# A change to a kernel

A Trainium2 kernel in raw Bass. Each change is traced through the code before it is run; then its result is given, and at the end why.

## The inputs

From the reference program:

~~~python
D_MODEL = 1024
BATCH = 1
SEQ = 256
DEPTH = 2
HEAD_DIM = 64
BLOCK = 128
EPS = 1e-6
DIL_PAIRS = ((128, 1), (512, 4), (2048, 16))
DIL_SLOTS = 6
A_HEADS = 18
A_WIDTH = A_HEADS * HEAD_DIM
A_OUT = DIL_SLOTS * HEAD_DIM
SSD_INNER = 2 * D_MODEL
SSD_HEADDIM = 64
SSD_HEADS = SSD_INNER // SSD_HEADDIM
SSD_GROUPS = 8
SSD_HPG = SSD_HEADS // SSD_GROUPS
SSD_STATE = 128
SSD_CONV = 4
SSD_CHUNK = 128
SSD_CONV_DIM = SSD_INNER + 2 * SSD_GROUPS * SSD_STATE
SB_HEADS = 18
SB_WIDTH = SB_HEADS * HEAD_DIM
N_BRANCHES = 3
IN_SPLITS = (A_WIDTH, A_WIDTH, A_WIDTH, SB_WIDTH, SB_WIDTH, SB_WIDTH,
             SSD_INNER, SSD_CONV_DIM, SSD_HEADS, N_BRANCHES * D_MODEL)
IN_WIDTH = 3 * A_WIDTH + 3 * SB_WIDTH + SSD_INNER + SSD_CONV_DIM + SSD_HEADS + N_BRANCHES * D_MODEL
PEER_HEADS = 8
PEER_NKEYS = 128
PEER_EXPERTS = PEER_NKEYS * PEER_NKEYS
PEER_DKEY = 128
PEER_TOPK = 16
PEER_TOKEN_BLOCK = 128
kernel_name = 'hybrid_dilated_ssd_stickbreak_peer'
def setup_inputs(seed: int = 0) -> dict:
    key = jax.random.key(seed)
    ks = jax.random.split(key, 20)
    def nrm(k, shape, scale):
        return jax.random.normal(k, shape, jnp.float32) * scale
    dt0 = jnp.exp(jax.random.uniform(ks[5], (DEPTH, SSD_HEADS), jnp.float32)
                  * (math.log(0.1) - math.log(0.001)) + math.log(0.001))
    return {
        'x': nrm(ks[0], (BATCH, SEQ, D_MODEL), 1.0),
        'norm_mix_g': 1.0 + nrm(ks[1], (DEPTH, D_MODEL), 0.02),
        'w_in': nrm(ks[2], (DEPTH, D_MODEL, IN_WIDTH), D_MODEL ** -0.5),
        'conv_w': nrm(ks[3], (DEPTH, SSD_CONV, SSD_CONV_DIM), SSD_CONV ** -0.5),
        'conv_b': nrm(ks[4], (DEPTH, SSD_CONV_DIM), 0.02),
        'dt_bias': dt0 + jnp.log(-jnp.expm1(-dt0)),
        'a_log': jnp.log(jax.random.uniform(ks[6], (DEPTH, SSD_HEADS), jnp.float32, 1.0, 16.0)),
        'd_skip': 1.0 + nrm(ks[7], (DEPTH, SSD_HEADS), 0.02),
        'ssd_norm_g': 1.0 + nrm(ks[8], (DEPTH, SSD_INNER), 0.02),
        'w_branch_a': nrm(ks[9], (DEPTH, A_OUT, D_MODEL), A_OUT ** -0.5),
        'w_branch_b': nrm(ks[10], (DEPTH, SSD_INNER, D_MODEL), SSD_INNER ** -0.5),
        'w_branch_c': nrm(ks[11], (DEPTH, SB_WIDTH, D_MODEL), SB_WIDTH ** -0.5),
        'w_out': nrm(ks[12], (DEPTH, D_MODEL, D_MODEL), D_MODEL ** -0.5),
        'norm_ffn_g': 1.0 + nrm(ks[13], (DEPTH, D_MODEL), 0.02),
        'peer_w_query': nrm(ks[14], (DEPTH, D_MODEL, PEER_HEADS * 2 * PEER_DKEY), D_MODEL ** -0.5),
        'peer_sub_keys': nrm(ks[15], (DEPTH, PEER_HEADS, 2, PEER_NKEYS, PEER_DKEY), PEER_DKEY ** -0.5),
        'peer_down': nrm(ks[16], (DEPTH, PEER_EXPERTS, D_MODEL), D_MODEL ** -0.5),
        'peer_up': nrm(ks[17], (DEPTH, PEER_EXPERTS, D_MODEL), PEER_HEADS ** -0.5),
        'final_norm_g': 1.0 + nrm(ks[18], (D_MODEL,), 0.02),
    }
def setup_inputs(seed=0):
    import zlib
    import numpy as np
    out = dict(_drawn_inputs(seed))
    spreads = {}
    factors = {}
    for name, (base, spread) in spreads.items():
        noise = np.random.default_rng([zlib.crc32(name.encode()), seed]).standard_normal(out[name].shape)
        drawn = base * np.exp(spread * noise) if base else spread * noise
        out[name] = jnp.asarray(drawn.astype(out[name].dtype))
    for name, factor in factors.items():
        out[name] = (out[name] * factor).astype(out[name].dtype)
    return out
~~~

## The kernel

This version passes the check below. Parts that the changes do not touch are left out, as marked.

~~~python
from contextlib import ExitStack
import numpy as np
import concourse.bass as bass
from concourse import mybir
F32 = mybir.dt.float32
F32R = mybir.dt.float32r
BF16 = mybir.dt.bfloat16
U32 = mybir.dt.uint32
ALU = mybir.AluOpType
ACT = mybir.ActivationFunctionType
AX = mybir.AxisListType
P = 128
LAYERS, SEQ, D = 2, 256, 1024
TT = SEQ // P
KD = D // P
HD = 64
A_HEADS, A_SLOTS, A_GROUPS = 18, 6, 3
DILATION = (1, 4, 16)
A_W, C_W, A_OUT = A_HEADS * HD, 18 * HD, A_SLOTS * HD
C_HEADS = 18
SSD_IN, GROUPS, HPG, NSTATE = 2048, 8, 4, 128
SSD_H = GROUPS * HPG
CONV = SSD_IN + 2 * GROUPS * NSTATE
KEYS, TOPK, RH = 128, 16, 8
EPS = 1e-6
NEG = -3.0e38
RING = 4
CW = 512
V_CH, QK_CH, X_CH, Z_CH, G_CH = 5, 9, 8, 4, 6
C_V, C_QK = 0, V_CH
C_X = C_QK + QK_CH
C_Z = C_X + X_CH
C_G = C_Z + Z_CH
CHUNKS = C_G + G_CH
U_C = 4 * CHUNKS
U_B = U_C + 2 * (C_W + A_OUT) // (2 * P)
U_O = U_B + 2 * SSD_IN // (2 * P)
U_Q = U_O + KD
U_K = (U_Q + 8, U_Q + 17)
FIRST = KEYS // 2
U_E = U_K[1] + 1
U_U = U_E + FIRST
U_S = U_U + FIRST
UNITS = U_E + 2 * KEYS
LOW_POOL = U_K[0]
LOW_MIXED = (U_U + FIRST // 2 + RING) // RING * RING
AHEAD, GATE_EXP = 32, 28
HOT = 4
BANK_TOKENS = CW // FIRST
BATCHES, GROUPS_OF_ROUTES = SEQ // HOT, SEQ // BANK_TOKENS
assert GROUPS_OF_ROUTES == FIRST - AHEAD == FIRST // 2 and BANK_TOKENS == 2 * HOT
V_COLS = 2 * A_W + SSD_H
def chunk_of_stream(c):
    return 4 * c if c < CHUNKS else U_Q + 4 * (c - CHUNKS) + (c >= CHUNKS + 2)
def slot_units(slot):
    return len(range(slot, UNITS, RING))
# ... lines 57 to 64 stand in the diff
        order[a0 + 4 + 4 * j].append(("a_mix", j))
    for j in range(A_SLOTS):
        order[a0 + 4 * j].append(("a_score", j))
    c0 = a0 + 4 * A_SLOTS + 1
    for p in range(C_HEADS // 2):
        order[c0 + 2 + 4 * p].append(("c_sum", p))
        order[c0 + 4 + 4 * p].append(("c_mix", p))
    for p in range(C_HEADS // 2):
        order[c0 + 4 * p].append(("c_score", p))
# ... lines 74 to 90 stand in the diff
    order[U_O + 1].append(("turn_merged", 1))
    order[U_K[0]].append(("key_scores", 0))
    for i in range(4):
        order[U_K[0] + 2 + 2 * i].append(("top_keys", i))
# ... lines 95 to 100 stand in the diff
        def at(name, shape, offset, dtype=F32):
            return nc.alloc_sbuf_tensor_at(name, [P, *shape], dtype, offset=base + 4 * offset)
        fence = ctx.enter_context(nc.sbuf_tensor("fence", [P, 53200], F32))
# ... lines 104 to 107 left out
        w_hi = at("w_hi", [RING, 1024], 10240, F32R)
        w_lo = at("w_lo", [RING, 1024], 14336, F32R)
# ... lines 110 to 118 left out
        xt = at("xt", [32, SEQ], ar + 13888)
# ... lines 120 to 161 left out
        q_hi = at("q_hi", [16, SEQ], ar + 16384, F32R)
        q_lo = at("q_lo", [16, SEQ], ar + 16384 + 4096, F32R)
        sc = at("sc", [TT, 16, KEYS], ar)
# ... lines 165 to 172 left out
        pick = at("pick", [3, TT, RH, TOPK], tk + 3072)
# ... lines 174 to 189 left out
        pp = ctx.enter_context(nc.psum_tensor("pp", [P, 4, 512], F32))
        pm = ctx.enter_context(nc.psum_tensor("pm", [P, 4, 512], F32))
        class Signal:
            def __init__(self, name, per_layer, start=0):
                self.sem = ctx.enter_context(nc.semaphore(name))
                self.per, self.start = per_layer, start
            def at(self, l, n):
                return l * self.per + (n + self.start)
        sg_raw = [Signal(f"raw_landed{s}", 16 * slot_units(s)) for s in range(RING)]
        sg_hi = Signal("high_ready", UNITS, 1)
        sg_lo = [Signal(f"low_ready{s}", slot_units(s), 1) for s in range(RING)]
        sg_used = Signal("unit_used", UNITS, 1)
        sg_sq, sg_root, sg_rstd, sg_xn = (Signal(n, 4) for n in ("squares", "roots", "rstd_ready", "xn_ready"))
        sg_turn, sg_hh, sg_hl = Signal("xn_turned", 16), Signal("h_high", 32), Signal("h_low", 32)
        sg_ev, sg_cv, sg_xs, sg_ql = Signal("chunk_out", 28), Signal("conv_step", 128), Signal("conv_silu", 4), Signal("query_low", 4)
        sg_dt, sg_dta, sg_dtp = Signal("dt_vector", 4), Signal("dt_scalar", 5), Signal("dt_sums", 1)
        sg_as, sg_ab, sg_am, sg_ae, sg_ar = Signal("a_scores", 18), Signal("a_biased", 18), Signal("a_max", 6), Signal("a_exp", 6), Signal("a_scaled", 12)
        sg_at, sg_ap, sg_apv, sg_ay = Signal("a_turned", 18), Signal("a_turned_out", 18), Signal("a_mixed", 6), Signal("a_out", 6)
        sg_cz, sg_cl, sg_csp, sg_cc = Signal("c_scores", 18), Signal("c_log", 54), Signal("c_softplus", 18), Signal("c_summed", 18)
        sg_cw, sg_cpv, sg_cy = Signal("c_weights", 18), Signal("c_mixed", 9), Signal("c_out", 9)
        sg_sr, sg_s1, sg_sgm, sg_se, sg_sb = Signal("s_steps", 16), Signal("s_turned", 16), Signal("s_segments", 16), Signal("s_decay", 16), Signal("s_bt_out", 8)
        sg_sc, sg_sx, sg_sm, sg_s2, sg_st, sg_sd = Signal("s_cb_out", 16), Signal("s_inputs", 16), Signal("s_masked", 16), Signal("s_products", 16), Signal("s_state_out", 8), Signal("s_sum", 48)
        sg_yh, sg_yl = Signal("y_high", 3), Signal("y_low", 3)
        sg_bq, sg_br, sg_bt, sg_bh, sg_bl = Signal("b_squares", 3), Signal("b_rstd", 1), Signal("b_turned", 16), Signal("b_high", 16), Signal("b_low", 16)
# ... lines 214 to 220 stand in the diff
        sg_hot, sg_rt, sg_free = Signal("one_hots", 2 * BATCHES), Signal("routes", 2 * BATCHES, 2), Signal("route_banks_free", 2 * GROUPS_OF_ROUTES, 2)
        sg_ge, sg_gl = Signal("gelu", KEYS), Signal("weighted", 3 * FIRST)
        sg_wm, sg_gh, sg_gw = Signal("hidden_weighted", FIRST // 4), Signal("hidden_high", FIRST), Signal("hidden_low", FIRST)
# ... lines 224 to 227 left out
        sg_mix = Signal("mix_constants", 48)
        s_fin = ctx.enter_context(nc.semaphore("final_step"))
        s_fina = ctx.enter_context(nc.semaphore("final_scalar"))
        s_out = ctx.enter_context(nc.semaphore("out_stored"))
        s_fg = ctx.enter_context(nc.semaphore("final_g_landed"))
        def merges(n):
            return (2, 6, 8, 12, 16, 20)[n]
        def final_of(n):
            return 6 * (n // 2) + (2 if n % 2 == 0 else 6)
        def a_head(j, g):
            h = g * A_SLOTS + j
            return h // 2, HD * (h % 2), HD * h
        def down_v(j):
            return 0 if j == 0 else 2 * j - 1
        def up_v(j):
# ... lines 243 to 245 left out
        def _(sp):
# ... lines 247 to 250 left out
            with sp.Fori(0, LAYERS) as l:
# ... lines 252 to 254 left out
                with sp.Fori(1, UNITS // RING) as i:
# ... lines 256 to 265 left out
        def _(pool):
            pool.wait_ge(s_x, 16)
            with pool.Fori(0, LAYERS) as l:
# ... lines 269 to 273 left out
                def low(s, hi_count):
                    pool.wait_ge(sg_hi.sem, sg_hi.at(l, hi_count))
                    pool.tensor_tensor(w_lo[:, s, :], raw[:, s, :], w_hi[:, s, :].bitcast(F32), ALU.subtract).then_inc(sg_lo[s].sem, 1)
# ... lines 277 to 294 left out
        def _(pe):
            pe.sem_inc(sg_used.sem, sg_used.start)
            pe.sem_inc(sg_rt.sem, sg_rt.start)
            pe.wait_ge(s_init, INIT)
            with pe.Fori(0, LAYERS) as l:
                def wait(sig, n):
                    pe.wait_ge(sig.sem, sig.at(l, n))
                def transpose(dst, src):
                    return pe.transpose(dst, src, ident[0:src.shape[0], 0:src.shape[0]])
                def unit_ready(u):
                    wait(sg_lo[u % RING], u // RING + 1)
                def chunk_unit_fm(c, q, rhs_hi, rhs_lo):
# ... lines 307 to 309 left out
                    for s in range(2):
                        for m in range(4):
                            dst = pp[:, 2 * pair + m // 2, SEQ * (m % 2):SEQ * (m % 2 + 1)]
                            col = slice(CW * s + P * m, CW * s + P * (m + 1))
# ... lines 314 to 318 left out
                    last.then_inc(sg_used.sem, 1)
                def chunk_unit_tm(c, q):
# ... lines 321 to 323 left out
                    for s in range(2):
                        k = 2 * q + s
                        col = slice(CW * s, CW * (s + 1))
                        for t in range(TT):
                            tok = slice(P * t, P * (t + 1))
                            dst = pp[:, 2 * pair + t, :]
# ... lines 330 to 332 left out
                    last.then_inc(sg_used.sem, 1)
                def pair_free(c):
# ... lines 335 to 345 left out
                    else:
                        wait(sg_ql, b - CHUNKS + 1)
                def half_slab(u, s, k, lhs_hi, lhs_lo, pair, tiles=range(TT), start=False, stop=False):
                    col = slice(CW * s, CW * (s + 1))
                    for t in tiles:
                        tok = slice(P * t, P * (t + 1))
                        dst = pp[:, 2 * pair + t, :]
# ... lines 353 to 364 left out
                def dt_sums(_n):
                    wait(sg_mix, 48)
                    wait(sg_dt, 3)
                    pe.matmul(pm[:, 3, 0:SSD_H], lower, da[:, 1, :], start=True, stop=True)
                    pe.matmul(pm[:, 3, SSD_H:2 * SSD_H], upper, da[:, 0, :], start=True, stop=True).then_inc(sg_dtp.sem, 1)
                def a_score(j):
                    wait(sg_ev, C_QK + 5)
                    for g in range(A_GROUPS):
# ... lines 373 to 376 left out
                        tile, part, _ = a_head(j, g)
# ... lines 378 to 381 left out
                def a_turn(j):
# ... lines 383 to 387 left out
                def a_mix(j):
# ... lines 389 to 393 left out
                    part = HD * (j % 2)
                    dst = pm[part:part + HD, 3, :]
                    for g in range(A_GROUPS):
                        _, _, col = a_head(j, g)
# ... lines 398 to 400 left out
                def c_score(p):
# ... lines 402 to 419 left out
                def c_mix(p):
# ... lines 421 to 423 left out
                    for i in range(2):
                        dst = pm[HD * i:HD * (i + 1), 2, :]
                        col = A_W + HD * (2 * p + i)
# ... lines 427 to 429 left out
                def ssd(n):
                    if n < 2 * GROUPS:
                        g, t = n // 2, n % 2
                        tok = slice(P * t, P * (t + 1))
                        wait(sg_xs, 4)
# ... lines 435 to 454 left out
                    if n >= 1:
# ... lines 456 to 471 left out
                        else:
                            last = pe.matmul(pm[:, 3, 256:512], xt[:, 24 + g, P:SEQ], s_state[:].rearrange("p h d -> p (h d)"), start=True, stop=True)
# ... lines 474 to 481 left out
                def turn_merged(h):
                    wait(sg_mt, merges(4 + h))
                    wait(sg_bl, 16)
                    for b in (2 * h, 2 * h + 1):
                        for k in (2 * b, 2 * b + 1):
# ... lines 487 to 493 stand in the diff
                    for name, arg in ORDER[u]:
                        if name in steps:
                            steps[name](arg)
                turn_x(0, 0)
                turn_x(0, 1)
                for c in range(CHUNKS):
                    pair_free(c)
                    for q in range(4):
                        if c == 0:
                            wait(sg_hl, 8 + 2 * q + 2)
                        if C_QK <= c < C_Z:
# ... lines 505 to 511 left out
                for u in range(U_C, U_B):
                    half, q = divmod(u - U_C, slabs // 2)
# ... lines 514 to 530 left out
                    last.then_inc(sg_used.sem, 1)
                    between(u)
                for u in range(U_B, U_O):
# ... lines 534 to 541 left out
                    last.then_inc(sg_used.sem, 1)
# ... lines 543 to 551 left out
                for u in range(U_O, U_O + 4):
                    if (u - U_O) % 2 == 0:
                        wait(sg_mt, merges(4 + (u - U_O) // 2))
                    out_unit(u, range(TT)).then_inc(sg_used.sem, 1)
# ... lines 556 to 558 left out
                last.then_inc(sg_t0.sem, 1)
                for u in range(U_O + 4, U_Q):
                    out_unit(u, [1]).then_inc(sg_used.sem, 1)
                    if u == U_Q - 2:
                        turn_x(1, 0)
                turn_x(1, 1)
# ... lines 565 to 581 stand in the diff
                        if c == CHUNKS:
                            wait(sg_hl, 24 + 2 * q + 2)
                        chunk_unit_fm(c, q, h_hi, h_lo)
                        between(chunk_of_stream(c) + q)
                    if c % 2 == 1:
                        key_scores((c - CHUNKS) // 2, pm if c == CHUNKS + 1 else pp)
                def down(slot, turn, bank, midway=None):
                    pe.wait_ge(sg_lo[slot].sem, sg_lo[slot].at(l, turn))
                    for k in range(KD):
                        if midway and k == KD // 2:
                            midway()
                        col = slice(P * k, P * (k + 1))
                        wh, wl = w_hi[:, slot, col], w_lo[:, slot, col]
                        dst = pm[:, bank, 0:SEQ]
                        pe.matmul(dst, wh, h_hi[:, k, :], start=(k == 0), stop=False)
                        pe.matmul(dst, wh, h_lo[:, k, :], start=False, stop=False)
                        last = pe.matmul(dst, wl, h_hi[:, k, :], start=False, stop=(k == KD - 1))
                    last.then_inc(sg_used.sem, 1)
                def up_tile(slot, t, lhs_hi, lhs_lo, stop=False):
                    tok = slice(P * t, P * (t + 1))
                    for half in range(2):
                        col = slice(CW * half, CW * (half + 1))
                        dst = pp[:, 2 * t + half, :]
                        pe.matmul(dst, lhs_hi[:, tok], w_hi[:, slot, col], start=False, stop=False, skip_group_check=True)
                        pe.matmul(dst, lhs_hi[:, tok], w_lo[:, slot, col], start=False, stop=False, skip_group_check=True)
                        last = pe.matmul(dst, lhs_lo[:, tok], w_hi[:, slot, col], start=False, stop=stop, skip_group_check=True)
                    return last
                def up(slot, turn, lhs_hi, lhs_lo, midway=None):
# ... lines 610 to 614 left out
                    last.then_inc(sg_used.sem, 1)
                def routes(half, n, bank, b):
                    if b == 0:
                        pe.wait_ge(sg_free.sem, sg_free.at(l, n + (GROUPS_OF_ROUTES * half - 1)))
                    pe.wait_ge(sg_hot.sem, sg_hot.at(l, 2 * n + (BATCHES * half + b + 1)))
                    for r in range(HOT):
                        c = FIRST * (HOT * b + r)
# ... lines 622 to 633 stand in the diff
                last.then_inc(sg_xj.sem, 1)
# ... lines 635 to 648 stand in the diff
                    for r in range(RING):
                        n = RING * i + (r - AHEAD)
                        routes(0, n, r % 2, 0)
                        first_down(i, r, midway=lambda: routes(0, n, r % 2, 1))
                def first_up(i, r, midway=None):
                    pe.wait_ge(sg_gw.sem, sg_gw.at(l, RING * i + (r + 1)))
                    up((U_U + r) % RING, i + ((U_U + r) // RING + 1), g_hi[:, r % 2, :], g_lo[:, r % 2, :], midway=midway)
                with pe.Fori(0, FIRST // RING // 2) as i:
                    for r in range(RING):
                        first_up(i, r)
                with pe.Fori(FIRST // RING // 2, FIRST // RING) as i:
                    for r in range(RING):
                        n = RING * i + (r - FIRST // 2)
                        routes(1, n, r % 2, 0)
                        first_up(i, r, midway=lambda: routes(1, n, r % 2, 1))
                def other_down(i, v, j, bank):
                    pe.wait_ge(sg_ge.sem, sg_ge.at(l, j + (FIRST - 1)))
# ... lines 666 to 676 left out
                for t in range(TT):
                    for j in (FIRST - 2, FIRST - 1):
# ... lines 679 to 683 left out
                        if t == 1:
                            last.then_inc(sg_used.sem, 1)
# ... lines 686 to 688 left out
        def _(act):
# ... lines 690 to 693 left out
            with act.Fori(0, LAYERS) as l:
                def wait(sig, n):
                    act.wait_ge(sig.sem, sig.at(l, n))
                def high(u):
                    act.wait_ge(sg_raw[u % RING].sem, sg_raw[u % RING].at(l, 16 * (u // RING + 1)))
                    wait(sg_used, max(u - RING + 1, 0))
                    act.activation(w_hi[:, u % RING, :], raw[:, u % RING, :], ACT.Copy).then_inc(sg_hi.sem, 1)
# ... lines 701 to 712 left out
                def norm(n):
                    first = 0 if n == 0 else U_Q
# ... lines 715 to 723 left out
                def evacuate(c):
                    if C_X <= c < C_Z:
                        return
                    wait(sg_used, chunk_of_stream(c) + 4)
                    pair = 2 * (c % 2)
                    for b in range(2):
                        src = pp[:, pair + b, :]
                        if c < C_QK:
                            w = min(CW, V_COLS - CW * c)
                            last = act.activation(v[:, b, CW * c:CW * c + w], src[:, 0:w], ACT.Copy)
                        elif c < C_X:
                            first = 4 * (c - C_QK) + 2 * b
                            for m in (0, 1):
                                is_q = (first + m) // 9 % 2 == 0
                                last = act.activation(qk[:, first + m, :], src[:, SEQ * m:SEQ * (m + 1)], ACT.Copy,
                                                      scale=HD ** -0.5 if is_q else 1.0)
                        elif c < C_G:
                            last = act.activation(z[:, b, CW * (c - C_Z):CW * (c - C_Z + 1)], src, ACT.Silu)
                        elif c < CHUNKS:
                            last = act.activation(gates[:, b, CW * (c - C_G):CW * (c - C_G + 1)], src, ACT.Sigmoid)
                        else:
                            tile = 4 * (c - CHUNKS) + 2 * b
# ... lines 746 to 755 stand in the diff
                    wait(sg_dt, 1)
                    act.activation(dtt[:], dt[:], ACT.Abs).then_inc(sg_dta.sem, 1)
                    wait(sg_dta, 2)
# ... lines 759 to 764 stand in the diff
                    wait(sg_am, j + 1)
                    act.activation(a_p[:, :, 0:P], a_p[:, :, 0:P], ACT.Exp, bias=stat[:, 4:5], accum_out=stat[:, 6:7])
                    act.activation(a_p[:, :, P:3 * P], a_p[:, :, P:3 * P], ACT.Exp, bias=stat[:, 5:6], accum_out=stat[:, 7:8]).then_inc(sg_ae.sem, 1)
                def a_turn(j):
                    if j >= 1:
                        wait(sg_apv, j)
                    for g in range(A_GROUPS):
                        wait(sg_at, 3 * j + g + 1)
                        act.activation(a_pt[:, g, :], pm[:, g, 0:384], ACT.Copy).then_inc(sg_ap.sem, 1)
                def a_mix(j):
                    wait(sg_apv, j + 1)
                    row = slice(HD * (j % 2), HD * (j % 2) + HD)
                    act.activation(yt[row, j // 2, :], pm[row, 3, 0:SEQ], ACT.Copy).then_inc(sg_ay.sem, 1)
                def c_score(p):
# ... lines 779 to 798 left out
                def ssd(n):
                    if n < 2 * GROUPS:
                        t = n % 2
                        if t == 0:
# ... lines 803 to 805 left out
                            act.activation(s_bt[:], pm[:, 0, 384:512], ACT.Copy).then_inc(sg_sb.sem, 1)
# ... lines 807 to 810 left out
                    if n >= 1 and (n - 1) % 2 == 0:
                        wait(sg_s2, n)
                        act.activation(s_state[:].rearrange("p h d -> p (h d)"), pm[:, 3, 256:512], ACT.Copy).then_inc(sg_st.sem, 1)
                def split_y(i):
# ... lines 815 to 818 left out
                    act.activation(yt_hi[:, 4 * i:4 * i + 4, :], yt[:, 4 * i:4 * i + 4, :], ACT.Copy).then_inc(sg_yh.sem, 1)
                def ssd_norm(_n):
# ... lines 821 to 825 left out
                def turn_b(k):
                    wait(sg_bt, k + 1)
                    act.activation(yb_hi[:, k, :], pm[:, k % 4, 0:SEQ], ACT.Copy,
                                   scale=fmp[:, bass.ds(l, 1), 176 + k]).then_inc(sg_bh.sem, 1)
                def turn_merged(h):
                    for k in range(4 * h, 4 * h + 4):
                        wait(sg_mtt, k // 2 + 1)
# ... lines 833 to 851 stand in the diff
                def expert_high(v, i=0):
                    slot = v % RING
                    act.wait_ge(sg_raw[slot].sem, sg_raw[slot].at(l, i * 16 + 16 * (v // RING + 1)))
                    act.wait_ge(sg_used.sem, sg_used.at(l, RING * i + (v - RING + 1)))
                    act.activation(w_hi[:, slot, :], raw[:, slot, :], ACT.Copy).then_inc(sg_hi.sem, 1)
                def first_down(i, r):
                    act.wait_ge(sg_used.sem, sg_used.at(l, RING * i + (U_E + r + 1)))
                    act.activation(hid[:, bass.ds(RING * i + r, 1), :].rearrange("p o t -> p (o t)"), pm[:, r % 2, 0:SEQ], ACT.Gelu).then_inc(sg_ge.sem, 1)
                    expert_high(U_E + r + RING, i)
                def routes(half, n, bank):
                    act.wait_ge(sg_rt.sem, sg_rt.at(l, 2 * n + (BATCHES * half + 2)))
                    act.activation(route[:, :, bass.ds(BANK_TOKENS * n, BANK_TOKENS)], pm[:, 2 + bank, :].rearrange("p (t j) -> p j t", j=FIRST), ACT.Copy).then_inc(sg_free.sem, 1)
                with act.Fori(0, GATE_EXP // RING) as i:
                    for r in range(RING):
                        first_down(i, r)
                wait(sg_tk, n_tk - 12 - 4)
                act.activation(pick[:, 2], pick[:, 2], ACT.Exp).then_inc(sg_gx.sem, 1)
                with act.Fori(GATE_EXP // RING, AHEAD // RING) as i:
                    for r in range(RING):
                        first_down(i, r)
                with act.Fori(AHEAD // RING, FIRST // RING) as i:
                    for r in range(RING):
                        routes(0, RING * i + (r - AHEAD), r % 2)
                        first_down(i, r)
                def hidden_high(i, r):
# ... lines 877 to 885 stand in the diff
                    for r in range(RING):
# ... lines 887 to 894 stand in the diff
                def gelu(i, v, buf):
                    act.wait_ge(sg_used.sem, sg_used.at(l, RING * i + (U_S + v + 1)))
                    act.activation(g_act[:, buf, :], pm[:, buf, 0:SEQ], ACT.Gelu).then_inc(sg_ge.sem, 1)
# ... lines 898 to 902 left out
                with act.Fori(1, FIRST // 2 - 1) as i:
# ... lines 904 to 917 left out
        def _(dve):
# ... lines 919 to 925 left out
            with dve.Fori(0, LAYERS) as l:
                def wait(sig, n):
                    dve.wait_ge(sig.sem, sig.at(l, n))
                def low(u):
                    wait(sg_hi, u + 1)
                    dve.tensor_tensor(w_lo[:, u % RING, :], raw[:, u % RING, :], w_hi[:, u % RING, :].bitcast(F32), ALU.subtract).then_inc(sg_lo[u % RING].sem, 1)
# ... lines 932 to 941 left out
                def add_x(n, t):
                    if t == 0:
                        wait(sg_t0, n + 1)
                    else:
                        wait(sg_used, U_Q if n == 0 else UNITS)
                    if n == 0:
                        for half in range(2):
                            part = x[:, t, CW * half:CW * (half + 1)]
                            last = dve.tensor_tensor(part, part, pp[:, 2 * half + t, :], ALU.add)
                        last.then_inc(sg_xa.sem, 1)
                    else:
                        dve.tensor_copy(x[:, t, :], pp[:, 2 * t:2 * t + 2, :].rearrange("p a n -> p (a n)")).then_inc(sg_xa.sem, 1)
                def norm(n):
                    first = 0 if n == 0 else U_Q
# ... lines 956 to 969 left out
                def evacuate(c):
                    if c >= CHUNKS:
                        wait(sg_ev, c - X_CH + 1)
                        for b in range(2):
                            tile = 4 * (c - CHUNKS) + 2 * b
                            last = dve.tensor_tensor(q_lo[:, tile:tile + 2, :].rearrange("p a t -> p (a t)"), pp[:, 2 * (c % 2) + b, :],
                                                     q_hi[:, tile:tile + 2, :].rearrange("p a t -> p (a t)").bitcast(F32), ALU.subtract)
                        last.then_inc(sg_ql.sem, 1)
                    if not C_X <= c < C_Z:
                        return
                    wait(sg_used, 4 * c + 4)
                    for tap in range(4):
                        for m in range(4):
                            ch = 4 * (c - C_X) + m
                            src = pp[:, 2 * (c % 2) + m // 2, SEQ * (m % 2):SEQ * (m % 2 + 1)]
                            wk = fmp[:, bass.ds(l, 1), 16 + 4 * ch + 3 - tap]
                            if tap == 0:
                                ins = dve.tensor_scalar(xt[:, ch, :], src, wk, fmp[:, bass.ds(l, 1), 144 + ch], ALU.mult, ALU.add)
                            else:
                                wait(sg_cv, 16 * (c - C_X) + 4 * (tap - 1) + m + 1)
                                ins = dve.scalar_tensor_tensor(xt[:, ch, tap:SEQ], src[:, 0:SEQ - tap], wk, xt[:, ch, tap:SEQ], ALU.mult, ALU.add)
                            ins.then_inc(sg_cv.sem, 1)
                def dt_vector(_n):
                    wait(sg_ev, V_CH)
                    wait(sg_mix, 48)
                    dve.tensor_tensor(dt[:], v[:, :, 2 * A_W:V_COLS], rows[:, 0:32].unsqueeze(1).broadcast_to([P, TT, SSD_H]), ALU.add).then_inc(sg_dt.sem, 1)
                    wait(sg_dta, 4)
# ... lines 997 to 1002 stand in the diff
                    for g in range(A_GROUPS):
                        wait(sg_as, 3 * j + g + 1)
                        if j >= 1 and g == 0:
# ... lines 1006 to 1015 left out
                def c_score(p):
# ... lines 1017 to 1019 left out
                def c_mix(p):
# ... lines 1021 to 1032 left out
                def ssd(n):
# ... lines 1034 to 1078 left out
                def merge(n):
# ... lines 1080 to 1084 left out
                    elif branch == 0:
                        wait(sg_used, U_C + (6, 12)[half])
                    else:
                        wait(sg_used, U_B + 8 * half + 8)
# ... lines 1089 to 1092 left out
                    part = slice(CW * half, CW * (half + 1))
                    for t in range(TT):
                        gate = gates[:, t, D * branch + CW * half:D * branch + CW * (half + 1)]
                        dst = merged[:, t, part] if branch == 2 else mtmp[:, t, :]
# ... lines 1097 to 1101 left out
                    if branch != 2:
                        for t in range(TT):
                            wait(sg_mt, merges(n - 1) + 1 + t)
                            dve.tensor_tensor(merged[:, t, part], merged[:, t, part], mtmp[:, t, :], ALU.add).then_inc(sg_mt.sem, 1)
                def ssd_norm(_n):
# ... lines 1107 to 1117 left out
                def after(n):
                    dve.wait_ge(sg_tk.sem, sg_tk.at(l, n))
                    dve.sem_inc(s_apart)
                def step(ins):
                    made[0] += 1
                    ins.then_inc(sg_tk.sem, 1)
                    return made[0]
                def top16(rows_of_four):
                    firsts = [step(dve.max(val[:, 0:8], values)) for values, _, val, _ in rows_of_four]
                    seconds = []
                    for i, (values, scratch, val, _) in enumerate(rows_of_four):
                        if i % 2 == 0:
                            after(firsts[i + 1])
                        seconds.append(step(dve.match_replace(scratch, val[:, 0:8], values, NEG)))
                    thirds = []
                    for i, (_, scratch, val, _) in enumerate(rows_of_four):
                        if i % 2 == 0:
                            after(seconds[i + 1])
                        thirds.append(step(dve.max(val[:, 8:16], scratch)))
                    for values, _, val, idx in rows_of_four:
                        step(dve.max_index(idx[:, 0:8], val[:, 0:8], values))
                    after(thirds[-1])
# ... lines 1140 to 1159 stand in the diff
                for i in range(4, 8):
                    top_keys(i)
                after(made[0])
# ... lines 1163 to 1177 left out
                pg = pick[:, 2].rearrange("p t h k -> p (t h) k")
# ... lines 1179 to 1202 left out
                wait(sg_ix, 1)
# ... lines 1204 to 1206 left out
                for part in range(3):
                    wait(sg_ixe, 1 if part == 0 else 3 + 2 * part)
                    dve.tensor_copy(gate_p[:, part, :], gate_t[:, part, :]).then_inc(sg_ixe.sem, 1)
                    if part < 2:
                        wait(sg_ixe, 4 + 2 * part)
                        dve.tensor_tensor(gate_t[:, part + 1, :], gate_t[:, part, :], gate_p[:, part, :], ALU.subtract).then_inc(sg_ixe.sem, 1)
# ... lines 1213 to 1215 left out
                def one_hots(half, n, buf):
                    dve.wait_ge(sg_rt.sem, sg_rt.at(l, n + (BATCHES * half - 1)))
                    tok = bass.ds(HOT * n, HOT)
# ... lines 1219 to 1222 left out
                    dve.tensor_tensor(hot_e[:, buf], ks.unsqueeze(1).broadcast_to([P, HOT, FIRST]), each(place_t[:, 1, tok], FIRST), ALU.is_equal).then_inc(sg_hc.sem, 1)
                    dve.tensor_tensor(hot_r[:, buf], iota_b[:].unsqueeze(1).broadcast_to([P, HOT, KEYS]), each(place_t[:, 0, tok], KEYS), ALU.is_equal)
                    dve.wait_ge(sg_hc.sem, sg_hc.at(l, n + (BATCHES * half + 1)))
                    dve.tensor_tensor(hot_c[:, buf], hot_e[:, buf].unsqueeze(1).broadcast_to(cols), gate_p[:, :, tok].unsqueeze(3).broadcast_to(cols), ALU.mult).then_inc(sg_hot.sem, 1)
                with dve.Fori(0, BATCHES // 4) as i:
                    for r in range(4):
# ... lines 1229 to 1234 stand in the diff
                    dve.wait_ge(sg_gh.sem, sg_gh.at(l, RING * i + (r + 1)))
# ... lines 1236 to 1242 stand in the diff
                        if r % 2 == 0:
                            weigh_four(2 * i + r // 2)
                        hidden_low(i, r)
                with dve.Fori(FIRST // RING // 2, FIRST // RING) as i:
# ... lines 1247 to 1249 left out
                def weigh(j, buf):
                    dve.wait_ge(sg_ge.sem, sg_ge.at(l, j + (FIRST + 1)))
# ... lines 1252 to 1257 left out
                def expert_low(v, i=0):
                    s = v % RING
                    dve.wait_ge(sg_hi.sem, sg_hi.at(l, RING * i + (v + 1)))
                    dve.tensor_tensor(w_lo[:, s, :], raw[:, s, :], w_hi[:, s, :].bitcast(F32), ALU.subtract).then_inc(sg_lo[s].sem, 1)
# ... lines 1262 to 1323 left out
        for t0, s0 in ((0, 0), (P, 0), (P, P)):
# ... lines 1325 to 1331 left out
def kernel(x, norm_mix_g, w_in, conv_w, conv_b, dt_bias, a_log, d_skip, ssd_norm_g, w_branch_a, w_branch_b,
# ... lines 1333 to 1359 left out
    args = [nc.dram_tensor(n, a.shape, mybir.dt.from_np(a.dtype), kind="ExternalInput").ap() for n, a in arrays.items()]
    args.append(nc.dram_tensor("trunk_out", (SEQ, D), F32, kind="ExternalOutput").ap())
# ... lines 1362 to 1364 left out
~~~

## The check

Each version is built for the chip and then run in the instruction-level simulator with its race detector on. The run must end, and the outputs must be finite and agree with the reference within bounds. A version can fail by a data race, a semaphore race, a deadlock, NaN or inf, wrong values, a read of memory that it has not written, or a refusal by the build. The simulator fills memory that was never written with NaN and refuses most reads of bytes that still belong to an earlier tile.

## Change 1, to the kernel above

~~~diff
--- before.py
+++ after.py
@@ -57,8 +57,9 @@
 def make_order():
     order = {u: [] for u in range(UNITS)}
     for c in range(CHUNKS + 4):
-        order[chunk_of_stream(c) + 3].append(("evacuate", c))
+        order[chunk_of_stream(c) + 3].append(("evacuate" if c < CHUNKS else "query_out", c))
     order[23].append(("dt", 0))
+    order[26].append(("dt_sums", 0))
     a0 = 4 * (C_QK + 5) + 1
     for j in range(A_SLOTS):
         order[a0 + 2 + 4 * j].append(("a_turn", j))
@@ -74,17 +75,17 @@
     s0 = 4 * C_G
     assert c0 + 4 * (C_HEADS // 2) < s0
     for n in range(2 * GROUPS):
-        order[s0 + 2 * n].append(("ssd", n))
-    order[s0 + 4 * GROUPS].append(("ssd", 2 * GROUPS))
+        order[s0 + 1 + 2 * n].append(("ssd", n))
+    order[s0 + 1 + 4 * GROUPS].append(("ssd", 2 * GROUPS))
     for i in range(3):
         order[s0 + 1 + 2 * i].append(("split_y", i))
     order[U_C + 4].append(("merge", 0))
     order[U_C + 5].append(("merge", 1))
     order[U_C + 10].append(("merge", 2))
     order[U_C + 11].append(("merge", 3))
-    order[U_C + 9].append(("ssd_norm", 0))
     for k in range(16):
         order[U_C + 10 + k // 2].append(("turn_b", k))
+    order[U_B + 5].append(("ssd_norm", 0))
     order[U_B + 7].append(("merge", 4))
     order[U_B + 9].append(("turn_merged", 0))
     order[U_B + 15].append(("merge", 5))
@@ -95,6 +96,7 @@
     order[U_K[1]].append(("key_scores", 1))
     return order
 ORDER = make_order()
+URGENT = ("merge", "query_out")
 def build_trunk(nc, x_in, stream, fm_params, row_params, mix_f32, mix_bf16, ident_in, iota_in, final_g, out):
     with ExitStack() as ctx:
         base = 16512
@@ -214,7 +216,7 @@
         sg_cd, sg_mt = Signal("c_half_done", 2), Signal("merge_step", 20)
         sg_mtt, sg_mh, sg_ml, sg_xa = Signal("merged_turned", 4), Signal("merged_high", 8), Signal("merged_low", 8), Signal("x_added", 4, 2)
         sg_t0 = Signal("first_tile_summed", 2)
-        sg_kv = Signal("key_scores_out", 4)
+        sg_kh, sg_kv = Signal("half_the_key_scores", 2), Signal("key_scores_out", 8)
         n_tk = 5 * 32 + 1 + 2 * (1 + 5 * 8) + 3 + 12 + 4
         sg_tk, sg_gx, sg_ix, sg_ixe = Signal("retrieval_step", n_tk), Signal("gate_exp", 1), Signal("picks_turned", 1), Signal("picks_out", 8)
         sg_xj, sg_hc = Signal("x_joined", 1), Signal("hot_columns", 2 * BATCHES)
@@ -487,7 +489,7 @@
                             for t in range(TT):
                                 last = transpose(pm[:, b, SEQ * (k % 2) + P * t:SEQ * (k % 2) + P * (t + 1)], merged[:, t, P * k:P * (k + 1)])
                         last.then_inc(sg_mtt.sem, 1)
-                steps = {"dt": dt_sums, "a_score": a_score, "a_turn": a_turn, "a_mix": a_mix,
+                steps = {"dt_sums": dt_sums, "a_score": a_score, "a_turn": a_turn, "a_mix": a_mix,
                          "c_score": c_score, "c_sum": c_sum, "c_mix": c_mix, "ssd": ssd, "turn_b": turn_b,
                          "turn_merged": turn_merged}
                 def between(u):
@@ -565,17 +567,18 @@
                 def key_scores(b, banks):
                     u = U_K[b]
                     unit_ready(u)
-                    wait(sg_ql, 2 * b + 2)
-                    for t in range(TT):
-                        tok = slice(P * t, P * (t + 1))
-                        for i in range(8):
+                    for part in range(2):
+                        wait(sg_ql, 2 * b + part + 1)
+                        for i in range(4 * part, 4 * part + 4):
                             hc = 8 * b + i
                             col = slice(P * i, P * (i + 1))
-                            dst = banks[:, 2 * t + i // 4, P * (i % 4):P * (i % 4 + 1)]
-                            pe.matmul(dst, q_hi[:, hc, tok], w_hi[:, u % RING, col], start=True, stop=False)
-                            pe.matmul(dst, q_hi[:, hc, tok], w_lo[:, u % RING, col], start=False, stop=False)
-                            last = pe.matmul(dst, q_lo[:, hc, tok], w_hi[:, u % RING, col], start=False, stop=True)
-                    last.then_inc(sg_used.sem, 1)
+                            for t in range(TT):
+                                tok = slice(P * t, P * (t + 1))
+                                dst = banks[:, 2 * t + part, P * (i % 4):P * (i % 4 + 1)]
+                                pe.matmul(dst, q_hi[:, hc, tok], w_hi[:, u % RING, col], start=True, stop=False)
+                                pe.matmul(dst, q_hi[:, hc, tok], w_lo[:, u % RING, col], start=False, stop=False)
+                                last = pe.matmul(dst, q_lo[:, hc, tok], w_hi[:, u % RING, col], start=False, stop=True)
+                        last.then_inc((sg_kh if part == 0 else sg_used).sem, 1)
                 for c in range(CHUNKS, CHUNKS + 4):
                     pair_free(c)
                     for q in range(4):
@@ -622,12 +625,12 @@
                         for part in range(3):
                             last = pe.matmul(pm[:, 2 + bank, c:c + FIRST], hot_r[:, b, r, :], hot_c[:, b, part, r, :], start=(part == 0), stop=(part == 2))
                     last.then_inc(sg_rt.sem, 1)
-                wait(sg_kv, 2)
+                wait(sg_kv, 4)
                 for j in range(RING):
                     if j >= 2:
                         wait(sg_ge, j - 1)
                     down((U_E + j) % RING, (U_E + j) // RING + 1, j % 2)
-                wait(sg_kv, 4)
+                wait(sg_kv, 8)
                 for t in range(TT):
                     for half in range(2):
                         last = pe.matmul(pp[:, 2 * t + half, :], ident[:], x[:, t, CW * half:CW * (half + 1)], start=True, stop=False, skip_group_check=True)
@@ -635,14 +638,17 @@
                 def first_down(i, r, midway=None):
                     pe.wait_ge(sg_ge.sem, sg_ge.at(l, RING * i + (r - 1)))
                     down((U_E + r) % RING, i + ((U_E + r) // RING + 1), r % 2, midway)
-                with pe.Fori(1, AHEAD // RING) as i:
+                with pe.Fori(1, AHEAD // RING - 1) as i:
                     for r in range(RING):
                         first_down(i, r)
-                wait(sg_tk, n_tk)
-                for i in range(3):
-                    for t in range(TT):
-                        last = transpose(pm[:, 2 + i // 2, SEQ * (i % 2) + P * t:SEQ * (i % 2) + P * (t + 1)], pick[:, i, t].rearrange("p h k -> p (h k)"))
-                last.then_inc(sg_ix.sem, 1)
+                for r in range(RING):
+                    if r == RING - 1:
+                        wait(sg_tk, n_tk)
+                        for i in range(3):
+                            for t in range(TT):
+                                last = transpose(pm[:, 2 + i // 2, SEQ * (i % 2) + P * t:SEQ * (i % 2) + P * (t + 1)], pick[:, i, t].rearrange("p h k -> p (h k)"))
+                        last.then_inc(sg_ix.sem, 1)
+                    first_down(AHEAD // RING - 1, r)
                 wait(sg_ixe, 2)
                 pe.sem_inc(s_apart)
                 with pe.Fori(AHEAD // RING, FIRST // RING) as i:
@@ -746,10 +752,10 @@
                             last = act.activation(q_hi[:, tile:tile + 2, :].rearrange("p a t -> p (a t)"), src, ACT.Copy)
                     last.then_inc(sg_ev.sem, 1)
                     if C_Z <= c < C_G:
-                        i = c - C_Z
                         wait(sg_cv, 128)
-                        q = xt[:, 8 * i:8 * i + 8, :]
-                        act.activation(q, q, ACT.Silu).then_inc(sg_xs.sem, 1)
+                        for i in ((0,), (1,), (2, 3), ())[c - C_Z]:
+                            q = xt[:, 8 * i:8 * i + 8, :]
+                            act.activation(q, q, ACT.Silu).then_inc(sg_xs.sem, 1)
                 def dt_scalar(_n):
                     wait(sg_mix, 48)
                     act.activation(ea[:], rows[:, 32:64], ACT.Exp).then_inc(sg_dta.sem, 1)
@@ -759,6 +765,7 @@
                     act.activation(dtt[:], dtt[:], ACT.Exp, scale=-1.0).then_inc(sg_dta.sem, 1)
                     wait(sg_dta, 3)
                     act.activation(dtt[:], dtt[:], ACT.Ln, bias=1.0).then_inc(sg_dta.sem, 1)
+                def dt_sums(_n):
                     wait(sg_dtp, 1)
                     act.activation(ed[:].rearrange("p a h -> p (a h)"), pm[:, 3, 0:64], ACT.Exp).then_inc(sg_dta.sem, 1)
                 def a_score(j):
@@ -833,19 +840,26 @@
                         act.activation(m_hi[:, k, :], pm[:, k // 2, SEQ * (k % 2):SEQ * (k % 2 + 1)], ACT.Copy).then_inc(sg_mh.sem, 1)
                 def key_scores(b):
                     banks = pm if b == 0 else pp
-                    wait(sg_used, U_K[b] + 1)
-                    for t in range(TT):
-                        act.activation(sc[:, t, 8 * b:8 * b + 8, :].rearrange("p a n -> p (a n)"),
-                                       banks[:, 2 * t:2 * t + 2, :].rearrange("p a n -> p (a n)"), ACT.Copy).then_inc(sg_kv.sem, 1)
-                steps = {"evacuate": evacuate, "dt": dt_scalar, "a_score": a_score, "a_turn": a_turn, "a_mix": a_mix,
+                    for part in range(2):
+                        if part == 0:
+                            wait(sg_kh, b + 1)
+                        else:
+                            wait(sg_used, U_K[b] + 1)
+                        for t in range(TT):
+                            sets = slice(8 * b + 4 * part, 8 * b + 4 * part + 4)
+                            act.activation(sc[:, t, sets, :].rearrange("p a n -> p (a n)"), banks[:, 2 * t + part, :], ACT.Copy).then_inc(sg_kv.sem, 1)
+                steps = {"evacuate": evacuate, "dt": dt_scalar, "dt_sums": dt_sums, "query_out": evacuate, "a_score": a_score, "a_turn": a_turn, "a_mix": a_mix,
                          "c_score": c_score, "c_sum": c_sum, "ssd": ssd, "split_y": split_y, "ssd_norm": ssd_norm,
                          "turn_b": turn_b, "turn_merged": turn_merged, "key_scores": key_scores}
                 norm(0)
                 for u in range(U_E):
+                    for name, arg in ORDER[u]:
+                        if name in steps and name in URGENT:
+                            steps[name](arg)
                     if not U_O + 4 <= u < U_Q:
                         high(u + RING)
                     for name, arg in ORDER[u]:
-                        if name in steps:
+                        if name in steps and name not in URGENT:
                             steps[name](arg)
                     if u == U_Q - 1:
                         norm(1)
@@ -877,9 +891,11 @@
                     act.wait_ge(sg_wm.sem, sg_wm.at(l, i + (r // RING + 1)))
                     act.wait_ge(sg_used.sem, sg_used.at(l, RING * i + (U_U + r - 1)))
                     act.activation(g_hi[:, r % 2, :], hid[:, bass.ds(RING * i + r, 1), :].rearrange("p o t -> p (o t)"), ACT.Copy).then_inc(sg_gh.sem, 1)
-                def first_up(i, r, last=False):
+                def first_up(i, r, last=False, n=None):
                     if not last:
                         hidden_high(i, r + 1)
+                    if n is not None:
+                        routes(1, n, r % 2)
                     expert_high(U_U + r + RING, i)
                 hidden_high(0, 0)
                 with act.Fori(0, FIRST // RING // 2) as i:
@@ -887,8 +903,7 @@
                         first_up(i, r)
                 def ups_with_routes(i, last):
                     for r in range(RING):
-                        routes(1, RING * i + (r - FIRST // 2), r % 2)
-                        first_up(i, r, last and r == RING - 1)
+                        first_up(i, r, last and r == RING - 1, RING * i + (r - FIRST // 2))
                 with act.Fori(FIRST // RING // 2, FIRST // RING - 1) as i:
                     ups_with_routes(i, False)
                 ups_with_routes(FIRST // RING - 1, True)
@@ -997,6 +1012,7 @@
                     dve.scalar_tensor_tensor(dt[:], dt[:], 0.0, dtt[:], ALU.max, ALU.add).then_inc(sg_dt.sem, 1)
                     wait(sg_dt, 2)
                     dve.scalar_tensor_tensor(da[:], dt[:], -1.0, ea[:].unsqueeze(1).broadcast_to([P, TT, SSD_H]), ALU.mult, ALU.mult).then_inc(sg_dt.sem, 1)
+                def dt_sums(_n):
                     wait(sg_dta, 5)
                     dve.tensor_tensor(dtd[:], dt[:, 0, :], ed[:, 1, :], ALU.mult).then_inc(sg_dt.sem, 1)
                 def a_score(j):
@@ -1140,20 +1156,23 @@
                     for _, scratch, val, idx in rows_of_four:
                         step(dve.max_index(idx[:, 8:16], val[:, 8:16], scratch))
                 def top_keys(n):
-                    b, t = n // 4, n // 2 % 2
-                    wait(sg_kv, 2 * b + t + 1)
+                    t = n % 2
+                    wait(sg_kv, n + 1)
                     dve.sem_inc(s_apart)
-                    sets = range(8 * b + 4 * (n % 2), 8 * b + 4 * (n % 2) + 4)
+                    sets = range(4 * (n // 2), 4 * (n // 2) + 4)
                     top16([(sc[:, t, hc, :], tkt[:, hc % 4, 0:KEYS], t_val[:, t, hc // 2, hc % 2], t_idx[:, t, hc // 2, hc % 2]) for hc in sets])
-                steps = {"evacuate": evacuate, "dt": dt_vector, "a_score": a_score, "c_score": c_score, "c_mix": c_mix,
+                steps = {"evacuate": evacuate, "dt": dt_vector, "dt_sums": dt_sums, "query_out": evacuate, "a_score": a_score, "c_score": c_score, "c_mix": c_mix,
                          "ssd": ssd, "split_y": split_y, "merge": merge, "ssd_norm": ssd_norm, "turn_b": turn_b,
                          "turn_merged": turn_merged, "top_keys": top_keys}
                 norm(0)
                 for u in range(U_E):
+                    for name, arg in ORDER[u]:
+                        if name in steps and name in URGENT:
+                            steps[name](arg)
                     if u + RING < LOW_POOL and not U_O + 4 <= u < U_Q:
                         low(u + RING)
                     for name, arg in ORDER[u]:
-                        if name in steps:
+                        if name in steps and name not in URGENT:
                             steps[name](arg)
                     if u == U_Q - 1:
                         norm(1)
@@ -1229,6 +1248,7 @@
                         one_hots(0, 4 * i + r, r % 2)
                 def weigh_four(n):
                     cols = bass.ds(4 * n, 4)
+                    dve.wait_ge(sg_ge.sem, sg_ge.at(l, 4 * n + 4))
                     dve.tensor_tensor(hid[:, cols, :].rearrange("p a t -> p (a t)"), hid[:, cols, :].rearrange("p a t -> p (a t)"),
                                       route[:, cols, :].rearrange("p a t -> p (a t)"), ALU.mult).then_inc(sg_wm.sem, 1)
                 def hidden_low(i, r):
@@ -1236,7 +1256,6 @@
                     dve.tensor_tensor(g_lo[:, r % 2, :], hid[:, bass.ds(RING * i + r, 1), :].rearrange("p o t -> p (o t)"),
                                       g_hi[:, r % 2, :].bitcast(F32), ALU.subtract).then_inc(sg_gw.sem, 1)
                 wait(sg_free, GROUPS_OF_ROUTES)
-                wait(sg_ge, FIRST)
                 dve.sem_inc(s_apart)
                 with dve.Fori(0, FIRST // RING // 2) as i:
                     for r in range(RING):
~~~

### Trace

1. The hunks in order.
 - `make_order`: evacuations of chunks 32 to 35 become `query_out`; `dt_sums` gets its own step at 26; `ssd` moves one unit later; `ssd_norm` moves from U_C + 9 to U_B + 5.
 - `URGENT`: merge and query_out run before `high`/`low` on ACT and DVE.
 - Signals: new `sg_kh` (2 per layer), `sg_kv` 4 to 8.
 - PE steps: `dt` becomes `dt_sums`.
 - PE `key_scores`: two parts, each with its own `sg_ql` wait, writing pm or pp banks 2t + part.
 - PE waits on `sg_kv`: 2 to 4 and 4 to 8.
 - PE pick transposes into pm banks 2 and 3 move before the last `first_down` of trip 7.
 - ACT: xt SiLU regrouped; `dt_sums` split off; `key_scores` in four copies; step loop; `routes` placed after `hidden_high`.
 - DVE: `dt_sums` split off; `top_keys` renumbered; step loop; the `sg_ge` wait moves into `weigh_four`.

2. Constants: CHUNKS = 32, U_C = 128, U_B = 140, U_O = 156, U_Q = 164, U_K = (172, 181), U_E = 182, U_U = 246. Chunks 32 to 35 begin at units 164, 168, 173 and 177, so their evacuations stand at 167, 171, 176 and 180.

3. dt split. ACT increments `sg_dta` for ea, Abs, Exp, Ln (4), then ed (5). DVE increments `sg_dt` to 3 in `dt_vector`, then 4. PE at 26 waits for `sg_dt` 3, which DVE and ACT reach from their unit 23 steps, and these need only `sg_ev` 5 from chunk 4 (unit 19). pm bank 3 has its next printed user, `a_score`, at a0 = 57. The counts match the Signals, and no cycle forms.

4. SiLU groups. c = 22, 23, 24, 25 handle i = 0, 1, (2, 3), none: four increments of `sg_xs`, all behind `wait(sg_cv, 128)`. PE `ssd` waits for 4. Closed.

5. `ssd` at 105, 107, ..., 135, and n = 16 at 137; `turn_b` 0 follows at 138. The order ssd 0, split 0, ssd 1, split 1 is unchanged. Does `ssd_norm` at 145 come before its use? Merge 4, the first merge of branch 1, is at 147, later on DVE's queue. The bodies of `ssd_norm` and of PE `turn_b` are left out, so whether `turn_b` waits on `b_rstd` cannot be decided.

6. Urgent merges. Merge 1 at 133 waits for `sg_used` U_C + 6 = 134, the end of unit 133. DVE issued low(133) at u = 129, and PE increments before `between(133)`. Merge 3 at 139 waits for 140, likewise. Merge 4 at 147 waits for 148. `high(u + RING)` itself waits for `sg_used` u + 1, so the new place adds no demand beyond what that call already made. No cycle.

7. `sg_kv` counts. ACT increments in order (b, part, t), so number n is 4b + 2 part + t. `top_keys(n)` uses t = n % 2 and sets from 4(n // 2), and waits for n + 1. n = 0: sets 0 to 3, tile 0. n = 3: sets 4 to 7, tile 1. n = 7: sets 12 to 15, tile 1, count 8. PE waits for 4 before touching pm and 8 before touching pp. Consistent.

8. Which query chunks does each part read? Chunk 32 fills q tiles 0 to 3, and part 0 of b = 0 reads hc 0 to 3 after `sg_ql` 1; part 1 reads 4 to 7 after 2. For b = 1, part 0 reads 8 to 11 after 3, and part 1 reads 12 to 15 after 4. The reads of q are covered, since DVE increments `sg_ql` after waiting on the ACT copy.

9. Which banks does each part write, and who still reads them? For b = 0 the banks are pm, while chunks 32 and 33 sit in pp. ACT reads pm banks 0 and 2 after `sg_kh` while PE writes 1 and 3, so those two are apart.

10. For b = 1 the banks are pp. `dst = banks[:, 2 * t + part, ...]` gives, in part 0, pp bank 0 for t = 0 and pp bank 2 for t = 1. ACT's evacuate reads `pp[:, pair + b, :]` with `pair = 2 * (c % 2)`: chunk 34 is in banks 0 and 1, chunk 35 in banks 2 and 3. DVE reads `pp[:, 2 * (c % 2) + b, :]`, the same banks. Part 0 waits only `wait(sg_ql, 2 * b + part + 1)` = 3, which is chunk 34. The old code waited for 4, chunk 35, before any score was written. Is chunk 35 out of bank 2 by another route?

11. Candidate orderings, in PE's program. Unit 180 ends chunk 35 and raises `sg_used` to 181; ACT's evacuate(35) waits for exactly `chunk_of_stream(35) + 4` = 181 and only then begins. PE's `between(180)` holds `query_out` and `top_keys`, neither in PE's `steps`, so PE waits for nothing there. `unit_ready(181)` waits for `sg_lo[1]`; the low needs high(181), which ACT issues at u = 177, before the evacuation at u = 180. It therefore orders nothing after evacuate(35). `sg_ql` 3 comes from DVE's unit 176 step, also earlier.

12. With real numbers: at `sg_used` = 181 ACT starts copying pp bank 2 then 3 into q_hi tiles 12 to 15, and DVE follows with the subtraction from the same banks. PE meanwhile runs hc = 8: t = 0 to bank 0, then t = 1 with `start=True` to bank 2 columns 0 to 127. Nothing separates that write from the ACT and DVE reads. It is a write over data still to be read, and also a TensorE write beside an ACT read of one bank × quadrant, which the Trainium skill (PSUM) says the hardware does not arbitrate and reports as a collision. It happens in every layer.

13. Pick transposes: PE waits for `sg_tk` n_tk before down 31. DVE needs gx, which ACT issues after 28 GELUs; PE has fed those and downs 28 to 30 do not depend on the transposes. pm banks 2 and 3 are apart from banks 0 and 1 of `down`. No cycle.

14. `weigh_four(n)` waits for `sg_ge` 4n + 4 before reading columns 4n to 4n + 3: n = 0 gives 4, n = 7 gives 32, n = 15 gives 64. ACT writes those columns in that order. Closed by the new line.

15. ACT `routes(1, n)` after `hidden_high(i, r + 1)`: the latter waits for up 4i + r − 1, whose midway routes n − 1 need a bank freed by an earlier ACT routes. Progress holds.

16. Ranking: the left-out `ssd_norm` dependence is only undecided. The pp bank 2 overwrite in step 12 is shown by printed lines. Corrupted queries could follow, but the race detector should report the unordered access first. The forecast is a data race on pp bank 2 between PE's first half of `key_scores(1)` and the ACT/DVE evacuation of chunk 35.

Verdict before the run: it fails with a data race (chance of passing: 4 in 100).

### Result

The version failed with a data race.

~~~text
PsumBankConflict: PSUM bank conflict (core 0): Activation READ(pp) and the earlier PE WRITE(pp) both use PSUM bank 2, partitions 0-31, and nothing orders them: the earlier instruction is PE instruction #3737 and engine Activation is only synchronized with PE instructions through #3720.
Prior Instruction I-5202 :  PE Matmult out=[dt.float32@pp_set+1280:[[2048, 128], [1, 128]]] in=[dt.float32r@w_lo_54_set+1280:[[4096, 128], [1, 128]], dt.float32r@q_hi_97_set+2688:[[4096, 128], [1, 128]]] start_tensor_calc=False stop_tensor_calc=False tile_size=(128, 128) tile_position=(0, 0) 
Current Instruction I-8594 : ACT Activation wait:S[unit_used]>=R[Activation_tmp_8591] out=[dt.float32r@q_hi_97_set+3072:[[4096, 128], [1, 512]]] in=[dt.float32@pp_set+1024:[[2048, 128], [1, 512]], 0, 1, 0] func=ActivationFunctionType.Copy 
~~~

## Trying a fix

Steps 10 to 12 found this. The PE write at pp+1280, from q_hi+2688, is hc 10 of tile 1 in bank 2. The Activation read at pp+1024 feeds q_hi+3072, tile 12 of chunk 35. Part 0 must use chunk 34's banks.

~~~diff
--- before.py
+++ after.py
@@ -575,5 +575,5 @@
                             for t in range(TT):
                                 tok = slice(P * t, P * (t + 1))
-                                dst = banks[:, 2 * t + part, P * (i % 4):P * (i % 4 + 1)]
+                                dst = banks[:, 2 * part + t, P * (i % 4):P * (i % 4 + 1)]
                                 pe.matmul(dst, q_hi[:, hc, tok], w_hi[:, u % RING, col], start=True, stop=False)
                                 pe.matmul(dst, q_hi[:, hc, tok], w_lo[:, u % RING, col], start=False, stop=False)
@@ -848,5 +848,5 @@
                         for t in range(TT):
                             sets = slice(8 * b + 4 * part, 8 * b + 4 * part + 4)
-                            act.activation(sc[:, t, sets, :].rearrange("p a n -> p (a n)"), banks[:, 2 * t + part, :], ACT.Copy).then_inc(sg_kv.sem, 1)
+                            act.activation(sc[:, t, sets, :].rearrange("p a n -> p (a n)"), banks[:, 2 * part + t, :], ACT.Copy).then_inc(sg_kv.sem, 1)
                 steps = {"evacuate": evacuate, "dt": dt_scalar, "dt_sums": dt_sums, "query_out": evacuate, "a_score": a_score, "a_turn": a_turn, "a_mix": a_mix,
                          "c_score": c_score, "c_sum": c_sum, "ssd": ssd, "split_y": split_y, "ssd_norm": ssd_norm,
~~~

Part 0 of key_scores(1) now writes pp banks 0 and 1, which sg_ql 3 shows empty of chunk 34. Part 1 writes banks 2 and 3 after sg_ql 4, when chunk 35 is out. ACT copies from the same indices, so sc keeps its layout, and no count or space changes. The remaining risk is a second fault behind this one, most likely in the moved ssd_norm, whose body is left out. Chance of passing: 87 in 100.

The patched version passed the check.

The run confirms that chunk 35's evacuation and the early scores are now apart, and no second fault appeared; the patched version was not run on a chip. The patch cures the fault and adds no wait. Part 0 of `key_scores(1)` may still start before `evacuate(35)` ends, so nothing of the change is given up. The risk named for the moved `ssd_norm` was a guess at a left-out body and did not show.

## Why change 1 failed

The deciding rule, from the message and the Trainium skill (PSUM), is that different engines' accesses to one bank × quadrant must be ordered. Before the change, `wait(sg_ql, 2 * b + 2)`, value 4, came before any score of the second half and protected the banks of chunk 35. A run on a chip would be at risk too: the code lets `start=True` scores replace unread queries, and the skill reports a hardware collision for overlapping accesses (not run).

The trace in hindsight. The forecast was right, and steps 10 to 12 decided it. The message shows hc = 10 where step 12 begins at hc = 8, in the same part and bank.

Step 3 is false where it says the unit 23 steps "need only `sg_ev` 5". Both dt bodies also have `wait(sg_mix, 48)`, which does no harm here. Step 3 also misplaces the next user of `pm` bank 3: `a0 = 4 * (C_QK + 5) + 1` is 41, not 57, and the first later step printed with bank 3 is `a_mix` at a0 + 4 = 45, since the body of PE's `a_score` is largely left out. Both still come after unit 26.

The results settle that nothing in the left-out lines orders `evacuate(35)` before part 0 in the failing version. Step 5 left `ssd_norm` open on left-out bodies. The patched version keeps it at U_B + 5 and passes, so its new place causes no failure in this check. Step 6's merge waits rest partly on the left-out mapping from n to branch and half; the pass bears out its finding of no cycle.

To carry over. When one wait for a whole set is split into waits for its parts, check the banks each part writes as well as the operands it reads. The dropped count may also have shown that a later chunk had left those PSUM banks.
